# A change to a kernel

A Trainium2 kernel in Tile. Each change is traced through the code before it is run; then its result is given, and at the end why.

## The inputs

From the reference program:

~~~python
D_MODEL = 2048
BATCH = 1
SEQ = 1024
DEPTH = 1
D_MIX = D_MODEL
SB_HEADS = 8
SB_HEAD_DIM = 128
SB_WIDTH = SB_HEADS * SB_HEAD_DIM
DF_HEADS = 8
DF_QK_DIM = 64
DF_V_DIM = 2 * DF_QK_DIM
DF_WIDTH = DF_HEADS * DF_V_DIM
ROPE_DIM = DF_QK_DIM // 4
ROPE_THETA = 500000.0
PLE_DIM = 256
Q_BLOCK = 128
NORM_EPS = 1e-6
SUBLN_EPS = 1e-5
LAMBDA_STD = 0.1
IN_SIZES = (SB_WIDTH, SB_WIDTH, SB_WIDTH, SB_WIDTH,
            DF_HEADS * 2 * DF_QK_DIM, DF_HEADS * 2 * DF_QK_DIM,
            DF_WIDTH, DF_WIDTH)
IN_COLS = sum(IN_SIZES)
kernel_name = "hybrid_stickbreak_diffattn_ple"
_drawn_inputs = setup_inputs
def setup_inputs(seed: int = 0) -> dict:
    key = jax.random.key(seed)
    ks = jax.random.split(key, 16)
    f32 = jnp.float32
    nrm = lambda k, shape, scale: jax.random.normal(k, shape, f32) * scale
    return {
        "x": nrm(ks[0], (BATCH, SEQ, D_MODEL), 1.0),
        "p": nrm(ks[1], (DEPTH, BATCH, SEQ, PLE_DIM), 1.0),
        "norm_mix_g": 1.0 + nrm(ks[2], (DEPTH, D_MODEL), 0.02),
        "w_in": nrm(ks[3], (DEPTH, D_MODEL, IN_COLS), D_MODEL ** -0.5),
        "lambda_q1": nrm(ks[4], (DEPTH, DF_QK_DIM), LAMBDA_STD),
        "lambda_k1": nrm(ks[5], (DEPTH, DF_QK_DIM), LAMBDA_STD),
        "lambda_q2": nrm(ks[6], (DEPTH, DF_QK_DIM), LAMBDA_STD),
        "lambda_k2": nrm(ks[7], (DEPTH, DF_QK_DIM), LAMBDA_STD),
        "subln_g": 1.0 + nrm(ks[8], (DEPTH, DF_V_DIM), 0.02),
        "w_out": nrm(ks[9], (DEPTH, D_MIX, D_MODEL), D_MIX ** -0.5),
        "norm_ple_g": 1.0 + nrm(ks[10], (DEPTH, D_MODEL), 0.02),
        "w_ple_gate": nrm(ks[11], (DEPTH, D_MODEL, D_MODEL), D_MODEL ** -0.5),
        "w_ple_proj": nrm(ks[12], (DEPTH, PLE_DIM, D_MODEL), PLE_DIM ** -0.5),
        "norm_final_g": 1.0 + nrm(ks[13], (D_MODEL,), 0.02),
    }
def setup_inputs(seed=0):
    import zlib
    import numpy as np
    out = dict(_drawn_inputs(seed))
    spreads = {}
    factors = {'norm_mix_g': 3.93,
     'lambda_k1': 6.312,
     'lambda_q2': 6.707,
     'subln_g': 69.371,
     'norm_ple_g': 200.0,
     'norm_final_g': 21.283,
     'p': 3.172,
     'w_ple_gate': 4.517,
     'w_ple_proj': 3.175}
    for name, (base, spread) in spreads.items():
        noise = np.random.default_rng([zlib.crc32(name.encode()), seed]).standard_normal(out[name].shape)
        drawn = base * np.exp(spread * noise) if base else spread * noise
        out[name] = __import__('jax').numpy.asarray(drawn.astype(out[name].dtype))
    for name, factor in factors.items():
        out[name] = (out[name] * factor).astype(out[name].dtype)
    return out
~~~

## The kernel

This version passes the check below. Parts that the changes do not touch are left out, as marked.

~~~python
import math
from collections import deque
from contextlib import ExitStack
from functools import partial
import numpy as np
import concourse.bass as bass
import concourse.tile as tile
from concourse import mybir
from concourse import bacc as _bacc
from concourse.bass_utils import run_bass_kernel_spmd
F32 = mybir.dt.float32
F32R = mybir.dt.float32r
# ... lines 13 to 16 left out
P = 128
D = 2048
S = 1024
HALF = 512
NK = D // P
H = 8
# ... lines 23 to 25 left out
KT = [2 * pc + k2 + 8 * kh for pc in range(4) for k2 in range(2) for kh in range(2)]
# ... lines 27 to 42 left out
def _body(ctx, nc, tc, ap):
# ... lines 44 to 46 left out
    wp = ctx.enter_context(tc.tile_pool(name="wp", bufs=2))
    ev = ctx.enter_context(tc.tile_pool(name="ev", bufs=1))
    pp = ctx.enter_context(tc.tile_pool(name="pp", bufs=2, space=PSUM))
    dram = ctx.enter_context(tc.tile_pool(name="dram", bufs=1, space=bass.MemoryType.DRAM))
    V, G, A, T = nc.vector, nc.gpsimd, nc.scalar, nc.tensor
# ... lines 52 to 74 left out
        V.tensor_scalar(lam, lam, LAM0, None, op0=ALU.add)
    lastadd, lastx, lastw, lastsig = [None], [None], [None], [None]
    def rstd_from(ms, scale, eps_t, eps, out, t):
        A.activation(out, ms, AF.Ln, bias=eps_t[:, 0:1], scale=scale)
        A.activation(out, out, AF.Exp, scale=-0.5)
        V.scalar_tensor_tensor(t, ms, eps / scale, out, op0=ALU.add, op1=ALU.mult)
        V.scalar_tensor_tensor(t, t, -0.5 * scale, out, op0=ALU.mult, op1=ALU.mult)
        V.scalar_tensor_tensor(out, t, 1.5, out, op0=ALU.add, op1=ALU.mult)
    class SumSq:
        def __init__(self, pool, tag, bufs=1, sq=("sq", 2)):
# ... lines 85 to 88 left out
        def add(self, t, eng=G):
# ... lines 90 to 93 left out
                s = ev.tile([P, HALF], F32, name="sq", tag=self.sq[0], bufs=self.sq[1])
# ... lines 95 to 98 left out
                s = ev.tile([P, HALF], F32, name="sq", tag="sq", bufs=2)
# ... lines 100 to 110 left out
    def split_scaled(kt, src, gcol, place=None):
# ... lines 112 to 121 left out
    def wprep(wsrc, pc, half, hd, by_halves=False, later=False):
        raw = wp.tile([P, 2, 2, 2, P], F32, name="wraw", tag="wraw", bufs=2)
        hi = wp.tile([P, 2, 2, 2, P], F32R, name="whi", tag="whi")
        lo = wp.tile([P, 2, 2, 2, P], F32R, name="wlo", tag="wlo")
# ... lines 126 to 130 left out
        def split(o):
            side.later(1, lambda: A.copy(hi[:, o], raw[:, o]))
            if keep is not None and half == 0:
                nc.sync.dma_start(lo.bitcast(F32), keep.bitcast(F32))
            else:
                side.later(side.wlo, partial(low, o))
        def part(o):
            lastw[0] = nc.sync.dma_start(raw[:, o], wsrc[pc][:, o])
            if later:
                return
            split(o)
# ... lines 142 to 145 left out
    class Stream:
# ... lines 147 to 150 left out
        def prep(self, **kw):
            hi, lo, second = wprep(*self.todo.popleft(), **kw)
# ... lines 153 to 212 left out
    def mixed(half, hd, t):
        ph, second, i = (0 if hd >= H else 1), hd % H >= 4, hd % 4
        S1, S2, S3, S4 = [comb_d[ph, j, i] for j in range(4)]
# ... lines 216 to 231 left out
        G.dma_start(S2, t, accum_op=ALU.add)
        G.dma_start(S4, t, accum_op=ALU.add)
    def attention(at, pz, half, hd, q, qz, K, KL, VV, sg, vg):
# ... lines 235 to 242 left out
        def scores(c, rb):
# ... lines 244 to 261 left out
            def masked():
                mask = masks[:, 0 if sb else 1, :]
                if rb == 3:
                    zm = ev.tile([P, P], F32, name="zm", tag="zm", bufs=1)
# ... lines 266 to 270 left out
        def weights(rb, c):
# ... lines 272 to 274 left out
            if sb:
                def one():
                    pt = at.tile([P, S], F32, name="pt", tag="pt")
                    if rb == 2 or rb == 1 and half == 0 and hd == 0:
                        bt = at.tile([P, S], F32, name="bt2", tag="qz")
                    else:
                        bt = at.tile([P, S], F32, name="bt", tag="bt", bufs=3)
                    A.activation(pt[:, vw], z[:, vw], AF.Sigmoid, scale=-SB_SCALE)
                    lastsig[0] = A.activation(bt[:, vw], z[:, vw], AF.Sigmoid, scale=SB_SCALE)
                    ws[rb] = pt, bt
                def two():
                    pt, bt = ws[rb]
                    st = at.tile([P, S], F32, name="st", tag="st")
                    V.tensor_tensor_scan(st[:, off + 1:nkey], pt[:, off:nkey - 1], pt[:, off:nkey - 1], initial=1.0, op0=ALU.mult, op1=ALU.bypass)
                    ws[rb] = st, bt
                def three():
                    st, bt = ws[rb]
                    V.tensor_tensor(bt[:, off + 1:nkey], st[:, off + 1:nkey], bt[:, off + 1:nkey], op=ALU.mult)
                    ws[rb] = bt
                side.later(1, one)
                side.later(3, two)
                side.later(5.5, three)
                return
            def top():
                mx = at.tile([P, 1], F32, name="mx", tag="mx", bufs=8)
                V.reduce_max(mx, z[:, vw], axis=AX.X, negate=True)
                side.later(DF[1], partial(one, mx))
            def one(mx):
                et = at.tile([P, S], F32, name="et", tag="pt" if c else "bt", bufs=2 if c else 3)
                l = at.tile([P, 1], F32, name="l", tag="l", bufs=8)
                A.activation(et[:, vw], z[:, vw], AF.Exp, bias=mx[:, 0:1], accum_out=l)
                es[rb, c] = et, l
            def two():
                et, l = es[rb, c]
                V.reciprocal(l, l)
                if c:
                    V.tensor_tensor(l, l, lam, op=ALU.mult)
                    A.activation(et[:, vw], et[:, vw], AF.Copy, scale=l[:, 0:1])
            def three():
                et, l = es[rb, 1]
                e0, r0 = es[rb, 0]
                V.scalar_tensor_tensor(e0[:, vw], e0[:, vw], r0[:, 0:1], et[:, vw], op0=ALU.mult, op1=ALU.subtract)
                ws[rb] = e0
            side.later(DF[0], top)
            side.later(DF[2], two)
            if c:
                side.later(DF[3], three)
        def values():
# ... lines 323 to 326 left out
            side.later(1, lambda: A.copy(v[:, 0], vps))
            def low():
                V.tensor_tensor(v[:, 1], vps, v[:, 0].bitcast(F32), op=ALU.subtract)
# ... lines 330 to 333 left out
        def turn(pr, g):
# ... lines 335 to 341 left out
            wh = at.tile([P, 2, 2 * P], F32R, name="awh", tag="awh")
            wl = at.tile([P, 2, 2 * P], F32R, name="awl", tag="awl")
            with tc.high_priority(offset=PRIO if sb else 0):
                parts(pr, g, tp, wh, wl)
        def parts(pr, g, tp, wh, wl):
# ... lines 347 to 354 left out
            def high():
                if g == 0:
                    A.copy(lead[:, 0], tp[:, 0, 0:P])
                A.copy(wh[:, o, :], tp[:, o, :])
            def low():
                if g == 0:
                    V.tensor_tensor(lead[:, 1], tp[:, 0, 0:P], lead[:, 0].bitcast(F32), op=ALU.subtract)
                V.tensor_tensor(wl[:, o, :], tp[:, o, :], wh[:, o, :].bitcast(F32), op=ALU.subtract)
            side.later(1, high)
            side.later(2, low)
        def mix(pr, g):
# ... lines 366 to 384 left out
            sm = ev.tile([P, 2, P], F32, name="sm", tag="sm", bufs=5)
            av = sm.rearrange("p a b -> p (a b)")
            side.later(1, lambda: A.copy(sm[:, 1, :], av4[:, 3, :]))
            def summed():
                V.reduce_sum(sm[:, 0, :], av4[:, 0:3, :].rearrange("p a b -> p b a"), axis=AX.X)
                if sb:
                    V.tensor_tensor(sg[:, ms_], av, sg[:, ms_], op=ALU.mult)
                    if pr == 1:
                        mixed(half, hd, sg)
# ... lines 394 to 396 left out
            def squared():
                sq = ev.tile([P, 2 * P], F32, name="sqv", tag="sm", bufs=5)
                A.activation(sq, av, AF.Square)
                V.scalar_tensor_tensor(sg[:, ms_], av, subg[:, 0:1], sg[:, ms_], op0=ALU.mult, op1=ALU.mult)
                sqh = ev.tile([P, 2 * P], F32R, name="sqh", tag="sm", bufs=5)
                A.copy(sqh, sq)
                sqs[pr] = sq, sqh
            def low():
                sq, sqh = sqs[pr]
                sql = ev.tile([P, 2 * P], F32R, name="sql", tag="sm", bufs=5)
                V.tensor_tensor(sql, sq, sqh.bitcast(F32), op=ALU.subtract)
                sqs[pr] = sq, sqh, sql
            side.later(3, squared)
            side.later(5, low)
        def norm(pr):
            ms_ = slice(pr * 2 * P, (pr + 1) * 2 * P)
            sq, sqh, sql = sqs[pr]
# ... lines 414 to 416 left out
            rs_ = ev.tile([P, 2 * P], F32, name="rsub", tag="sm", bufs=5)
            def roots():
                A.activation(rs_, msq, AF.Ln, bias=eps5[:, 0:1], scale=1.0)
                A.activation(rs_, rs_, AF.Exp, scale=-0.5)
            def step():
                V.scalar_tensor_tensor(sq, msq, SUB_EPS, rs_, op0=ALU.add, op1=ALU.mult)
                V.scalar_tensor_tensor(sq, sq, -0.5, rs_, op0=ALU.mult, op1=ALU.mult)
                V.scalar_tensor_tensor(rs_, sq, 1.5, rs_, op0=ALU.add, op1=ALU.mult)
                V.tensor_tensor(sg[:, ms_], sg[:, ms_], rs_, op=ALU.mult)
                if pr == 1:
                    mixed(half, hd, sg)
# ... lines 428 to 447 left out
        else:
            s0, s1, s2, t0 = [0, 2], [5, 8], [12, 15], 19
            last = t0 + gap * (n0 - 1)
            s3 = [last + 1, last + 5]
            ss = [s0, s1, s2, s3]
            t1 = s3[-1] + LATD[half]
            tv = s1[-1] + 2
        steps = [(t, partial(weights, rb, c)) for rb, ts in enumerate(ss) for c, t in enumerate(ts)]
        steps.append((tv, values))
        for pr, t, n in ((0, t0, n0), (1, t1, n1)):
            for g in range(n):
                if g:
                    steps.append((t + gap * g, partial(mix, pr, g - 1)))
                steps.append((t + gap * g, partial(turn, pr, g)))
            steps.append((t + gap * n + (2 if sb and half and pr else 0), partial(mix, pr, n - 1)))
            if not sb:
                steps.append((t + gap * n + (7 if tight else NORM_LAT), partial(norm, pr)))
        return steps
    with tc.tile_pool(name="at", bufs=2) as at, tc.tile_pool(name="pz", bufs=2, space=PSUM) as pz:
        SWAP = [i + 8 if i < 8 else i - 8 if i < 16 else i for i in range(32)]
        BUFS = {"cs": 1, "bt": 3}
        man = tc.manual_schedule(engines={T.engine})
        man.__enter__()
        PLACE = {
            "A11": [("x", kt) for kt in KT[0:4]],
            "A12": [("x", kt) for kt in KT[4:8]],
            "S2": [("x", kt) for kt in KT[8:12]],
            "S4": [("x", kt) for kt in KT[12:16]],
            "S1": [("at", t) for t in ("q", "k", "k2", "v2")],
            "S3": [("at", t) for t in ("v", "pt", "pt", "q")],
            "A22": [("at", t) for t in ("k", "k2", "v2", "v")],
        }
        WRING = [("wp", "whi"), ("at", "bt"), ("wp", "wlo"), ("at", "bt"), ("wp", "whi"), ("at", "bt"), ("wp", "wlo"),
                 ("at", "st"), ("at", "cs"), ("at", "st")]
        def ftile():
            return ev.tile([P, HALF], F32, name="hc", tag="f", bufs=4)
        class Seven:
            def __init__(self, w, n):
                self.w = w
                self.units = [(ph, u) for ph in range(2) for u in range(n)]
                self.wq, self.XC, self.T = {}, {}, {}
                self.made, self.late, self.slot = [], 0, 0
                self.xq = deque()
                self.after = None
                self.soon, self.ended, self.calm = [], {}, False
                self.extra, self.ticks = (), False
            def places(self, place, nm):
                where, t = place
                if where == "x":
                    hi = xp.tile([P, HALF], F32R, name=f"c{nm}h", tag=f"xh{t}")
                    lo = xp.tile([P, HALF], F32R, name=f"c{nm}l", tag=f"xl{t}")
                    return hi, lo
                hl = at.tile([P, 2, HALF], F32R, name=f"c{nm}", tag=t, bufs=2)
                return hl[:, 0, :], hl[:, 1, :]
            def split(self, nm, i, hi, lo, gain=None, raw=None, apart=False):
                raw = lo.bitcast(F32) if raw is None else raw
                if gain is None:
                    A.copy(hi, raw)
                else:
                    A.activation(hi, raw, AF.Copy, scale=gain)
                def low():
                    if gain is None:
                        V.tensor_tensor(lo, raw, hi.bitcast(F32), op=ALU.subtract)
                    else:
                        V.scalar_tensor_tensor(lo, raw, gain, hi.bitcast(F32), op0=ALU.mult, op1=ALU.subtract)
                    self.XC[nm, i] = hi, lo
                if apart:
                    self.soon.append((self.slot + 1, low))
                else:
                    low()
# ... lines 518 to 527 left out
            def load(self, u, parts=((0, slice(0, 4 * P)), (1, slice(0, 4 * P))), between=None):
                raw = wp.tile([P, 2, 4 * P], F32, name="wraw", tag="wraw", bufs=2)
                hi = wp.tile([P, 2, 4 * P], F32R, name="wfh", tag="whi")
                lo = wp.tile([P, 2, 4 * P], F32R, name="wfl", tag="wlo")
                for i, nm in enumerate(("A11", "A12")):
                    self.wq[u, 0, nm] = hi[:, i], lo[:, i]
                def fetch(k, f):
                    nc.sync.dma_start(raw[:, k, f], self.w(u, 0, k)[:, 0, f])
# ... lines 536 to 539 left out
                def cast(k=slice(0, 2), f=slice(0, 4 * P)):
                    A.copy(hi[:, k, f], raw[:, k, f])
                    V.tensor_tensor(lo[:, k, f], raw[:, k, f], hi[:, k, f].bitcast(F32), op=ALU.subtract)
                return cast, fetch
            def begin(self):
                rawt = [wp.tile([P, 2, 4 * P], F32, name="wraw", tag="wraw", bufs=2) for _ in range(2)]
                self.B = {11: rawt[0][:, 0], 12: rawt[0][:, 1], 21: rawt[1][:, 0], 22: rawt[1][:, 1]}
                self.b22 = ev.tile([P, 4 * P], F32, name="b22", tag="ssq")
                self.todo = []
                for n, (ph, u) in enumerate(self.units):
                    for nm, fn in self.sources(n):
                        self.todo.append(((u, ph, nm), nm == "S4", fn, partial(self.wload, n + 2, 22) if nm == "S4" else None))
# ... lines 552 to 563 left out
            def diff(self, nm, tag, a, b):
                t = at.tile([P, 4 * P], F32, name=nm, tag=tag)
                V.tensor_tensor(t, a, b, op=ALU.subtract)
                self.T[nm] = t
                return t
            def sources(self, n):
                ph, u = self.units[n]
                b22_ = self.b22 if n % 2 else self.B[22]
                def t2():
                    self.diff("T1", "awh", self.B[12], self.B[11])
                    self.wload(n + 1, 11)
                    return self.diff("T2", "awl", b22_, self.T["T1"])
                def t3():
                    t = self.diff("T3", "awh", self.B[12], b22_)
                    self.wload(n + 1, 12)
                    return t
                def t4():
                    t = self.diff("T4", "awl", self.B[21], self.T["T2"])
                    self.wload(n + 1, 21)
                    return t
                own = [("A11", lambda: self.B[11]), ("A12", lambda: self.B[21])] if ph else []
                return own + [("S2", t2), ("S1", lambda: self.T["T1"]), ("S3", t3), ("S4", lambda: b22_), ("A22", t4)]
            def whigh(self):
                i = len(self.made)
                if i == len(self.todo):
                    return
                _, minus, fn, _ = self.todo[i]
                src = fn()
                pool, tag = WRING[i % len(WRING)]
                if pool == "wp":
                    t = wp.tile([P, 2, 4 * P], F32R, name="wpr", tag=tag)
                else:
                    t = at.tile([P, 2, 4 * P], F32R, name="wpr", tag=tag, bufs=BUFS.get(tag, 2))
                if minus:
                    A.activation(t[:, 0], src, AF.Copy, scale=-1.0)
                else:
                    A.copy(t[:, 0], src)
                self.made.append((src, t))
            def wlow(self):
                i = self.late
                if i == len(self.todo):
                    return
                self.late += 1
                key, minus, _, then = self.todo[i]
                src, t = self.made[i]
                self.made[i] = None
                if minus:
                    V.scalar_tensor_tensor(t[:, 1], src, -1.0, t[:, 0].bitcast(F32), op0=ALU.mult, op1=ALU.subtract)
                else:
                    V.tensor_tensor(t[:, 1], src, t[:, 0].bitcast(F32), op=ALU.subtract)
# ... lines 614 to 616 left out
            def flush(self):
                while self.late < len(self.todo):
                    self.whigh()
                    self.wlow()
                while self.soon:
                    self.slot += 1
                    self.due()
            def due(self):
                fns = [fn for n, fn in self.soon if n <= self.slot]
                self.soon = [e for e in self.soon if e[0] > self.slot]
                for fn in fns:
                    fn()
            def step(self):
# ... lines 630 to 632 left out
                if self.slot in self.extra:
                    self.whigh()
                    self.wlow()
                self.due()
                for _ in range(3 if len(self.xq) > 8 and not self.calm else 2):
                    e = next((e for e in self.xq if e[0] <= self.slot), None)
                    if e:
                        self.xq.remove(e)
                        e[1]()
            def prod(self, u, ph, nm, o, start):
                self.product(u, ph, nm, o, start, tick=self.ticks and bool(side.q))
                if u == 7 and self.ended:
                    for k in range(4):
                        del self.XC[nm, k]
                self.after(u, ph, nm)
                self.step()
        gv = Seven(lambda u, ph, k: ap["w_vg"][u, ph, k], H)
        man2 = tc.manual_schedule(engines={V.engine, A.engine})
        man2.__enter__()
        gneg = ev.tile([P, NK], F32, name="gneg", tag="zm", bufs=1)
        KX = [[(KT[8 + i], KT[12 + i]) for i in range(4)], [(KT[i], KT[4 + i]) for i in range(4)]]
        def xsrc(hf, kt):
            return ap["xT"][kt * P:(kt + 1) * P, hf * HALF:hf * HALF + HALF]
        def gcol(kt):
            return gvec[:, 0, kt:kt + 1]
        raw1 = [at.tile([P, 2, HALF], F32, name="x1", tag=t, bufs=BUFS.get(t, 2)) for t in ("bt", "bt", "bt", "st")]
# ... lines 659 to 687 stand in the diff
        for _ in range(10):
            T.matmul(warm, onesr, wide, start=True, stop=True)
        first = {}
        def fetch(n):
            raw = wp.tile([P, H, P], F32, name="wraw", tag="wraw", bufs=2)
            hi = wp.tile([P, H, P], F32R, name="wfh", tag="whi")
            lo = wp.tile([P, H, P], F32R, name="wfl", tag="wlo")
            parts = [slice(0, 4), slice(4, 8)] if n == 0 else [slice(0, 8)]
            for f in parts:
                nc.sync.dma_start(raw[:, f, :], ap["w_vg0"][n][:, f, :])
            first[n] = raw, hi, lo, parts
        def cast(n, f):
            raw, hi, lo, _ = first[n]
            A.copy(hi[:, f], raw[:, f])
            V.tensor_tensor(lo[:, f], raw[:, f], hi[:, f].bitcast(F32), op=ALU.subtract)
        def ready(n):
            for f in first[n][3]:
                cast(n, f)
        def load2(i, eng):
            for c in range(2):
# ... lines 708 to 715 stand in the diff
        V.tensor_scalar(gneg, gvec[:, 0, :], -1.0, None, op0=ALU.mult)
        ready(1)
# ... lines 718 to 726 stand in the diff
                if todo:
                    todo.popleft()()
        aa = [pp.tile([P, HALF], F32, name="pa", tag=t, bufs=2) for t in ("acc", "acc", "t", "t")]
        for _ in range(2):
            z = pz.tile([P, 2, HALF], F32, name="paz", tag="z")
            aa += [z[:, 0, :], z[:, 1, :]]
        def outer(n):
            c, k = n // 4, n % 4
            hi, lo = first[n][1:3]
            xh, xl = gv.XC[("A11", "A12")[c], k]
            a, z = n == 0, n in (3, 7)
            groups = [range(0, 4), range(4, 8)] if n == 0 else [[u] for u in range(8)]
            for g in groups:
                for w, x, st, sp in ((hi, xh, a, False), (hi, xl, False, False), (lo, xh, False, z)):
# ... lines 741 to 755 stand in the diff
                        lastput = G.dma_start(vgpart_d[u], o)
                    else:
                        vput(o, 0, 1, 0, u)
                        fill.popleft()()
# ... lines 760 to 768 stand in the diff
                gv.wload(1, 22)
            if n == 4:
                with tc.issue_after(lastput.ins):
                    G.dma_start(subg, ap["subg"])
# ... lines 773 to 783 stand in the diff
            for (hf, c), v in t.items():
                nc.sync.dma_start(v, xsrc(hf, KX[1][i][c]))
            a1, b1, a2, b2 = t[1, 0], t[1, 1], t[0, 0], t[0, 1]
            def store(nm, v):
                G.dma_start(xcomb_d[("S1", "S2", "S3", "S4").index(nm), i], v)
            def one():
                A.activation(b2, b2, AF.Copy, scale=gcol(kb))
                V.scalar_tensor_tensor(b2, a2, gcol(ka), b2, op0=ALU.mult, op1=ALU.add)
                store("S1", b2)
                V.tensor_tensor(a2, a2, a1, op=ALU.subtract)
                store("S3", a2)
            def two():
                V.scalar_tensor_tensor(a1, a1, gneg[:, ka:ka + 1], b2, op0=ALU.mult, op1=ALU.add)
                store("S2", a1)
                V.scalar_tensor_tensor(b1, b1, gneg[:, kb:kb + 1], a1, op0=ALU.mult, op1=ALU.add)
                store("S4", b1)
            return one, two
        spares = []
        def spare():
            if not spares:
                t = at.tile([P, 2, HALF], F32, name="spare", tag="qz")
                spares.extend([t[:, 0, :], t[:, 1, :]])
            return spares.pop(0)
        def load_x(nm, i):
            hi, lo = gv.places(PLACE[nm][i], nm)
            ka, kb = KX[1][i]
            src = {"A11": (1, ka), "A12": (1, kb), "A22": (0, kb)}.get(nm)
            if src:
                raw = spare()
                nc.sync.dma_start(raw, xsrc(*src))
                return partial(gv.split, nm, i, hi, lo, gcol(src[1]), raw)
            nc.sync.dma_start(lo.bitcast(F32), xcomb_d[("S1", "S2", "S3", "S4").index(nm), i])
            return partial(gv.split, nm, i, hi, lo, gcol(ka) if nm == "S3" else None)
        ssa = [ev.tile([P, HALF], F32, name="ssa", tag=f"rstd{hf}", bufs=1) for hf in range(2)]
        def squares(n):
            ts = []
            for j in range(4):
                t = spare()
                A.dma_start(t, xsrc(j % 2, 2 * n + j // 2))
# ... lines 823 to 830 left out
            return partial(some_of, 0), partial(some_of, 2)
        X1 = {}
        def load_x1(i):
# ... lines 834 to 837 left out
            def fn():
                A.activation(hi, lo.bitcast(F32), AF.Copy, scale=gcol(kt))
                gv.lastx = V.scalar_tensor_tensor(lo, lo.bitcast(F32), gcol(kt), hi.bitcast(F32), op0=ALU.mult, op1=ALU.subtract)
                X1[kt] = hi, lo
            return fn
        def after(u, ph, nm):
            if u < H - 1:
                return
            if ph == 0:
                gv.xq.extend((gv.slot + 2, load_x(nm, i)) for i in range(4))
            elif nm in ("S2", "S4"):
                gv.xq.extend((gv.slot + 2, load_x1(i + (4 if nm == "S4" else 0))) for i in range(4))
        gv.after = after
        prod = gv.prod
        def rest_of(st_, first):
            u, ph, b, c, s1, u2 = st_
            nm, o_, t, hf, blk = ("A22", b, s1, 0, 0) if first else ("S4", c, u2, 1, 1)
            prod(u, ph, nm, o_, False)
# ... lines 856 to 862 stand in the diff
                last = ph == 1 and u == H - 1
                r = {}
                for e in ((1, 1), (1, 0), (0, 1), (0, 0)) if ph else ():
                    r[e] = ev.tile([P, HALF], F32, name="hr", tag="xt", bufs=4)
                    nc.sync.dma_start(r[e], vghalf_d[e + (u,)])
                early = ph == 0 and u in s1s
                s1 = s1s.pop(u) if early else ev.tile([P, HALF], F32, name="s1", tag="sq", bufs=2)
                if ph:
                    a = pp.tile([P, HALF], F32, name="pa", tag="acc", bufs=2)
                    prod(u, ph, "A11", a, True)
                    A.copy(s1, a)
                    if prev:
                        rest_of(prev, True)
                elif not early:
                    nc.sync.dma_start(s1, vgpart_d[u])
                if ph == 0 and u % 3 == 0:
                    b, c = [pp.tile([P, HALF], F32, name="pb", tag="acc", bufs=2) for _ in range(2)]
                else:
                    bc = pz.tile([P, 2, HALF], F32, name="pbc", tag="z")
                    b, c = bc[:, 0, :], bc[:, 1, :]
                prod(u, ph, "S2", b, True)
                u2 = at.tile([P, HALF], F32, name="u2", tag="sg", bufs=3)
# ... lines 885 to 892 stand in the diff
                    V.tensor_tensor(o, a, r[1, 0], op=ALU.add)
                    vput(o, ph, 1, 0, u)
                if ph:
                    rest_of(prev, False)
                    if not last:
                        p2()
                    prod(u, ph, "S1", c, True)
                else:
                    if prev:
                        rest_of(prev, True)
                    prod(u, ph, "S1", c, True)
                    if prev:
                        rest_of(prev, False)
                prod(u, ph, "S3", b, False)
                u3 = at.tile([P, HALF], F32, name="u3", tag="sg", bufs=3)
                V.tensor_tensor(u3, b, s1, op=ALU.add)
                if ph:
                    V.tensor_tensor(u3, u3, r[0, 1], op=ALU.add)
                o = ftile()
                V.tensor_tensor(o, c, u3, op=ALU.add)
                vput(o, ph, 0, 1, u)
                if ph:
                    V.tensor_tensor(s1, s1, r[0, 0], op=ALU.add)
                prev = u, ph, b, c, s1, u2
                if last:
                    p2()
                if ph:
                    gv.xq.extend((gv.slot + 3, fn) for fn in squares(u))
                    A.dma_start(h_d[1, KT[8 + u]], xsrc(1, KT[8 + u]))
                if ph == 0 and u < 4:
                    gv.xq.extend((gv.slot + 3, fn) for fn in visit(u))
                if ph == 0 and u in (4, 5, 6):
                    gv.xq.extend((gv.slot + 3, load_x(nm, i)) for i in ((0,), (1,), (2, 3))[u - 4] for nm in ("A11", "A12"))
# ... lines 926 to 929 left out
        for i in range(4):
            X1[KT[i]], X1[KT[4 + i]] = gv.XC["A11", i], gv.XC["A12", i]
        while gv.xq:
            gv.xq.popleft()[1]()
        side.written = True
        rstds = {}
        def norms():
            t = ev.tile([P, HALF], F32, name="ssq", tag="ssq")
            for hf in (1, 0):
                ps = pp.tile([P, HALF], F32, name="ssps", tag="t")
                T.matmul(ps, ones, ssa[hf], start=True, stop=True)
                side.later(1 if hf else 3, partial(rstd_from, ps, 1.0 / NK, eps6, EPS, ssa[hf], t))
                rstds[hf] = ssa[hf]
            with tc.issue_after(gv.lastx.ins):
# ... lines 944 to 946 left out
        def load_x0(kt):
# ... lines 948 to 950 left out
            def split():
                A.activation(hi, lo.bitcast(F32), AF.Copy, scale=gcol(kt))
                V.scalar_tensor_tensor(lo, lo.bitcast(F32), gcol(kt), hi.bitcast(F32), op0=ALU.mult, op1=ALU.subtract)
                X0[kt] = hi, lo
            return split
# ... lines 956 to 960 left out
        SUMS = "S1", "S2", "S3", "S4"
        def load_operand(ph, nm, i, eng=nc.sync):
            hi, lo = op.places(PLACE[nm][i], nm)
            a, b = KA[ph][i]
            src = {"A11": mixed_d[1, a], "A12": mixed_d[1, b], "A22": mixed_d[0, b]}.get(nm)
            if src is None:
                src = comb_d[ph, SUMS.index(nm), i]
            eng.dma_start(lo.bitcast(F32), src)
            return partial(op.split, nm, i, hi, lo, apart=ph > 0)
        XP = [("x", kt) for kt in KT]
        AT = [("at", t) for t in ("q", "k", "k2", "v2", "v", "pt", "pt", "q", "k", "k2", "v2", "v")]
        GPLACE = {"A11": XP[0:4] + AT[0:4], "A12": XP[4:12], "S2": AT[4:12], "S1": XP[12:16] + AT[0:4], "S4": XP[4:12],
                  "S3": XP[0:4] + AT[4:8], "A22": XP[12:16] + XP[8:12]}
        NEXT = {"A11": [("A11", 0)], "A12": [("A12", 0)], "S1": [("A11", 4)]}
        GNEXT = {("A11", 1): [("S1", 4)], ("A12", 0): [("S4", 0)], ("A12", 1): [("S4", 4)],
                 ("S2", 1): [("S3", 4)], ("S1", 1): [("A22", 0)], ("S4", 1): [("A22", 4)]}
        ssh = {}
        def gate_operand(nm, i, eng):
            hi, lo = op.places(GPLACE[nm][i], "g" + nm)
            src = {"A11": h_d[1, i], "A12": h_d[1, i + 8], "A22": h_d[0, i + 8]}.get(nm)
            if src is None:
                src = hcomb_d[SUMS.index(nm), i]
            gain = {"A11": i, "A12": i + 8, "A22": i + 8, "S3": i}.get(nm)
            if gain is not None:
                gain = gvec[:, 1, gain:gain + 1]
            eng.dma_start(lo.bitcast(F32), src)
            return partial(op.split, "g" + nm, i, hi, lo, gain, apart=True)
        def gate_loads(nm, i0, eng=nc.sync):
            e = [(op.slot + (3 if nm in ("A11", "A12") else 2), gate_operand(nm, i0 + j, eng)) for j in range(4)]
            if (nm, i0) in (("A11", 4), ("A12", 4)):
                xq.extendleft(reversed(e))
            else:
                xq.extend(e)
# ... lines 994 to 998 left out
        def row_squares(hf, o):
            n = nsq[3]
            nsq[3] += 1
            t = ev.tile([P, HALF], F32, name="rsq", tag=f"rstd{n % 2}", bufs=1)
            A.activation(t, o, AF.Square)
            add_squares(2 * hf, t)
        def put(o, ph, hf, ch):
            if ph:
                G.dma_start(h_d[hf, ch], o)
                op.soon.append((op.slot + 1, partial(row_squares, hf, o)))
            else:
                G.dma_start(h_d[hf, ch], o, accum_op=ALU.add)
        def after(u, ph, nm):
            if u == 7 and ph == 0:
                op.xq.extend((op.slot + 2, load_operand(1, nm, i)) for i in range(4))
            elif u == 7:
                op.calm = True
                for e in NEXT.get(nm, ()):
                    gate_loads(*e)
        op.after = after
        op.extra = 8, 12
        prod, product, wload, xq = op.prod, op.product, op.wload, op.xq
# ... lines 1021 to 1025 left out
        def weights_first(u, t0, t1):
            def load():
                raw = wp.tile([P, 2, 4 * P], F32, name="wraw", tag="wraw", bufs=2)
                for k in range(2):
                    nc.sync.dma_start(raw[:, k], ap["w_out"][u, 0, k][:, 0])
                hl = []
                def cast(k):
                    if not hl:
                        hl.extend(wp.tile([P, 2, 4 * P], F32R, name=f"wf{nm}", tag=f"w{nm}") for nm in ("hi", "lo"))
                    hi, lo = hl
                    A.copy(hi[:, k], raw[:, k])
                    def low():
                        V.tensor_tensor(lo[:, k], raw[:, k], hi[:, k].bitcast(F32), op=ALU.subtract)
                        op.wq[u, 0, ("A11", "A12")[k]] = hi[:, k], lo[:, k]
                    side.later(1, low)
                side.add([(t1 - t0 + 1.5 * k, partial(cast, k)) for k in range(2)])
            side.add([(t0, load)])
        def last_steps():
# ... lines 1044 to 1047 left out
            operands("S2", (25.5, 39), (25.6, 41), (29.5, 59), (29.6, 63))
# ... lines 1049 to 1052 left out
            operands("S4", (33.5, 67), (38.5, 70), (42.5, 73), (45.5, 75))
            operands("S1", (48.5, 67), (52.5, 69), (54.5, 72), (70.5, 81))
            operands("S3", (71.5, 84), (80.5, 89), (80.6, 91), (82.5, 94))
            operands("A22", (83.5, 98), (84.5, 101), (98.5, 108), (98.6, 110))
# ... lines 1057 to 1065 left out
        for half in (1, 0):
            tsl = slice(half * HALF, half * HALF + HALF)
            X = X0 if half == 0 else X1
            cs = at.tile([P, 2, HALF], F32, name="cs", tag="cs", bufs=1)
            G.dma_start(cs, ap["rope"][:, :, tsl])
            for hd in (ORDER0, ORDER1)[half]:
                sb = hd < H
                def f32t(nm):
                    return ev.tile([P, HALF], F32, name=nm, tag="f", bufs=4)
                if half == 0 and hd == H + 1:
                    side.add([(1.6, partial(A.preload_act_table_set, "natural_log_exp_and_others"))])
# ... lines 1077 to 1081 left out
                side.wlo = 4 if sb and half == 0 else 3
                rstd = rstds.get(half) if half == 0 or hd != ORDER1[0] else ssa[1]
                qk = {}
                if half == 1 and hd == ORDER1[-1]:
# ... lines 1086 to 1088 left out
                    side.add([(8 * pc + 7, partial(swap, pc)) for pc in range(4)])
# ... lines 1090 to 1096 left out
                sg = at.tile([P, HALF], F32, name="sg", tag="sg", bufs=3)
                fast = 0 < hd < H or (half == 0 and hd == H)
                def gate(sg=sg, vg=vg, fast=fast):
                    gf = vg[1]
                    if fast:
                        lastsig[0] = A.activation(sg, gf, AF.Sigmoid)
                    else:
                        A.activation(sg, gf, AF.Exp, scale=-1.0)
                        A.activation(sg, sg, AF.Ln, bias=1.0)
                        A.activation(sg, sg, AF.Exp, scale=-1.0)
                def gated(sg=sg, vg=vg):
                    V.tensor_tensor(sg, sg, vg[1], op=ALU.mult)
                acc = two_accs()
                if sb:
                    def taken(c, acc=acc, qk=qk, rstd=rstd, store_k=store_k):
# ... lines 1112 to 1118 left out
                        def low():
                            V.tensor_tensor(t[:, 1, :HALF], f, t[:, 0, :HALF].bitcast(F32), op=ALU.subtract)
                            if c:
                                store_k()
                        side.later(1, lambda: A.copy(t[:, 0, :HALF], f))
# ... lines 1124 to 1126 left out
                    side.add([(28, partial(taken, 0)), (31, partial(taken, 1))])
                    side.add([(t + (4 if half == 0 else 0), fn) for t, fn in ((36, partial(normed, 0)), (37, partial(normed, 1)), (38, gate), (41, gated))])
# ... lines 1129 to 1133 left out
                else:
                    def taken(c, acc=acc, qk=qk, rstd=rstd, store_k=store_k):
                        f, sw = f32t("qk"), f32t("sw")
                        if c == 0:
                            t = at.tile([P, 2, HALF], F32R, name="q", tag="q")
                            if nqz[0] % 8 < 2:
                                qzs[nqz[0] % 2] = at.tile([P, 2, HALF], F32R, name="qz", tag="qz")
                                G.memset(qzs[nqz[0] % 2].bitcast(F32), 0.0)
                            other = qk["qz"] = qzs[nqz[0] % 2]
                            nqz[0] += 1
                            V.scalar_tensor_tensor(f, acc[c], DF_SCALE, rstd, op0=ALU.mult, op1=ALU.mult)
                        else:
                            t = at.tile([P, 2, HALF + P], F32R, name="k", tag="k")
                            other = qk["kl"] = at.tile([P, 2, HALF], F32R, name="kl", tag="st")
# ... lines 1148 to 1200 left out
        for u in range(0, 8, 2):
            for nm in ("A11", "A12"):
                if nm == "A11":
                    aa = []
                for i in range(2):
                    if nm == "A11":
                        aa.append(pp.tile([P, HALF], F32, name="pa", tag="acc", bufs=2))
# ... lines 1208 to 1215 left out
                            s1s[i] = ev.tile([P, HALF], F32, name="s1", tag="sq", bufs=2)
                            nc.sync.dma_start(s1s[i], part_d[i])
        op.ticks = True
        gneg = ev.tile([P, NK], F32, name="gneg", tag="zm", bufs=1)
# ... lines 1220 to 1227 left out
                w = wp.tile([P, 2, 4 * P], F32, name="wraw", tag="wraw", bufs=2)
# ... lines 1229 to 1234 left out
                w = wp.tile([P, 2, 4 * P], F32, name="wraw", tag="wraw", bufs=2)
# ... lines 1236 to 1240 left out
                w = wp.tile([P, 2, 4 * P], F32, name="wraw", tag="wraw", bufs=2)
# ... lines 1242 to 1274 left out
        for u in range(8):
            for nm in ("S2", "S1", "S4"):
                for ks in range(2):
                    fn = {"S2": partial(second_diffs, u, ks), "S1": lambda u=u, ks=ks: raws[u % 2, ks, 11], "S4": lambda u=u, ks=ks: raws[u % 2, ks, 22]}[nm]
# ... lines 1279 to 1287 left out
        def sums(u, hq, a2, b1):
            a1, b2 = hq[:, 0, :], hq[:, 1, :]
            ga, ma, gb, mb = [g[:, k:k + 1] for k in (u, u + 8) for g in (gvec[:, 1, :], gneg)]
            def store(nm, v):
                nc.sync.dma_start(hcomb_d[SUMS.index(nm), u], v)
            def one():
                A.activation(b2, b2, AF.Copy, scale=gb)
                V.scalar_tensor_tensor(b2, a2, ga, b2, op0=ALU.mult, op1=ALU.add)
                store("S1", b2)
                V.tensor_tensor(a2, a2, a1, op=ALU.subtract)
                store("S3", a2)
            def two():
                V.scalar_tensor_tensor(a1, a1, ma, b2, op0=ALU.mult, op1=ALU.add)
                store("S2", a1)
                V.scalar_tensor_tensor(b1, b1, mb, a1, op0=ALU.mult, op1=ALU.add)
                store("S4", b1)
            return one, two
        hrows = {}
        def rest_of(st_, first):
            u, ph, b, c, s1, u2, hq = st_
# ... lines 1308 to 1325 left out
            ph, pl = [at.tile([P, 2, HALF], F32R, name=nm, tag="qz") for nm in ("ph", "pl")]
# ... lines 1327 to 1350 left out
        for ph in range(2):
            for u in range(8):
# ... lines 1353 to 1357 left out
                s1 = s1s.pop(u) if early else ev.tile([P, HALF], F32, name="s1", tag="sq", bufs=2)
# ... lines 1359 to 1442 left out
                r.append(pool.tile([P, HALF], F32, name="sums", tag=tag, bufs=n))
# ... lines 1444 to 1461 left out
        def p1(u):
# ... lines 1463 to 1467 left out
            s1 = ev.tile([P, HALF], F32, name="s1", tag="sq", bufs=2)
# ... lines 1469 to 1526 left out
            w = ev.tile([P, HALF], F32, name="s1", tag="sq", bufs=2)
# ... lines 1528 to 1599 left out
        def final1(ch, u_):
            t = ftile()
            nc.sync.dma_start(t, h_d[1, ch])
            def fn():
# ... lines 1604 to 1609 left out
        late = deque()
# ... lines 1611 to 1671 left out
        def partly(u, nm, tq, between=None):
# ... lines 1673 to 1701 left out
            s = sqs[u, c, tq] = ev.tile([P, Q], F32, name="sq", tag="sm", bufs=5)
# ... lines 1703 to 1834 left out
~~~

## The check

Each version is built for the chip and then run in the instruction-level simulator with its race detector on. The run must end, and the outputs must be finite and agree with the reference within bounds. A version can fail by a data race, a semaphore race, a deadlock, NaN or inf, wrong values, a read of memory that it has not written, or a refusal by the build. The simulator fills memory that was never written with NaN and refuses most reads of bytes that still belong to an earlier tile. Tile gives a tile its slot at its first write; tiles of one tag take their slots in the order in which the code first writes them, while other ready work may be reordered; a deadlock over slots is found when the kernel is built.

## Change 1, to the kernel above

~~~diff
--- before.py
+++ after.py
@@ -659,29 +659,30 @@
         raw2 = [at.tile([P, 2, HALF], F32, name="x2", tag=t, bufs=BUFS.get(t, 2)) for t in ("cs", "st")]
         raw2 = [[t[:, 0, :], t[:, 1, :]] for t in raw2] + [[ev.tile([P, HALF], F32, name="xt", tag="xt", bufs=4) for _ in range(2)] for _ in range(2)]
         def load1(c, i):
-            nc.sync.dma_start(raw1[i][:, c, :], xsrc(1, KX[0][i][c]))
+            A.dma_start(raw1[i][:, c, :], xsrc(1, KX[0][i][c]))
         def split1(c, i):
             nm = ("A11", "A12")[c]
             gv.split(nm, i, *gv.places(PLACE[nm][i], nm), gain=gcol(KX[0][i][c]), raw=raw1[i][:, c, :])
-        def combine(i):
+        def combined(nm, i):
             ka, kb = KX[0][i]
             (a2, b2), (a1, b1) = raw2[i], (raw1[i][:, 0, :], raw1[i][:, 1, :])
-            def one():
-                gv.split("A22", i, *gv.places(PLACE["A22"][i], "A22"), gain=gcol(kb), raw=b2)
-            def two():
-                A.activation(b2, b2, AF.Copy, scale=gcol(kb))
-                V.scalar_tensor_tensor(b2, a2, gcol(ka), b2, op0=ALU.mult, op1=ALU.add)
-            return [one, two, lambda: V.tensor_tensor(a2, a2, a1, op=ALU.subtract),
-                    lambda: V.scalar_tensor_tensor(a1, a1, gneg[:, ka:ka + 1], b2, op0=ALU.mult, op1=ALU.add),
-                    lambda: V.scalar_tensor_tensor(b1, b1, gneg[:, kb:kb + 1], a1, op0=ALU.mult, op1=ALU.add)]
-        def divide(nm, i):
-            raw = {"S1": raw2[i][1], "S3": raw2[i][0], "S2": raw1[i][:, 0, :], "S4": raw1[i][:, 1, :]}[nm]
-            gv.split(nm, i, *gv.places(PLACE[nm][i], nm), gain=gcol(KX[0][i][0]) if nm == "S3" else None, raw=raw)
+            if nm == "A22":
+                return [lambda: gv.split(nm, i, *gv.places(PLACE[nm][i], nm), gain=gcol(kb), raw=b2)]
+            hi, lo = gv.places(PLACE[nm][i], nm)
+            made1[nm, i] = raw = lo.bitcast(F32)
+            src, gain, other = {"S1": (b2, gcol(kb), a2), "S2": (a1, gneg[:, ka:ka + 1], made1.get(("S1", i))),
+                                "S3": (a1, gneg[:, ka:ka + 1], a2), "S4": (b1, gneg[:, kb:kb + 1], made1.get(("S2", i)))}[nm]
+            def make():
+                if nm == "S1":
+                    A.activation(a2, a2, AF.Copy, scale=gcol(ka))
+                V.scalar_tensor_tensor(raw, src, gain, other, op0=ALU.mult, op1=ALU.add)
+            return [make, lambda: gv.split(nm, i, hi, lo)]
+        made1 = {}
         def vput(o, ph, hf, blk, u):
             G.dma_start((vg_d if ph else vghalf_d)[hf, blk, u], o)
-        A.preload_act_table_set("natural_log_exp_and_others")
         for i in range(4):
             A.dma_start(raw1[i][:, 0, :], xsrc(1, KX[0][i][0]))
+        A.preload_act_table_set("natural_log_exp_and_others")
         warm = pp.tile([P, HALF], F32, name="warm", tag="t")
         wide = ev.tile([P, HALF], F32R, name="wide", tag="f", bufs=4)
         G.memset(wide.bitcast(F32), 1.0)
@@ -708,8 +709,6 @@
                 eng.dma_start(raw2[i][c], xsrc(0, KX[0][i][c]))
         fetch(0)
         fetch(1)
-        for i in range(4):
-            load1(1, i)
         cast(0, slice(0, 4))
         split1(0, 0)
         cast(0, slice(4, 8))
@@ -718,9 +717,12 @@
         split1(0, 1)
         todo = deque()
         for i in range(4):
-            todo.extend(combine(i))
-            todo.extend(partial(divide, nm, i) for nm in (("S2", "S1", "S4") if i < 2 else ("S2", "S1")))
-        todo.extend(partial(divide, "S3", i) for i in range(4))
+            m1, d1 = combined("S1", i)
+            m2, d2 = combined("S2", i)
+            todo.extend([m1, m2, d1, d2])
+        for nm in ("S3", "A22", "S4"):
+            for i in range(4):
+                todo.extend(combined(nm, i))
         s1s = {}
         def some(n):
             for _ in range(n):
@@ -741,15 +743,17 @@
                     for u in g:
                         T.matmul(aa[u], w[:, u, :], x, start=st, stop=sp, skip_group_check=True)
         fill = deque([gv.wlow, gv.whigh, gv.wlow] + [partial(some, 1)] * 3 + [gv.whigh, gv.wlow])
+        spots = [(ev, "sq", 2)] * 2 + [(ev, "f", 4)] * 3 + [(at, "sg", 3)] * 3
         for n in range(8):
+            if n < 4:
+                load1(1, n)
+                load2(n, A)
             outer(n)
             if n in (3, 7):
                 for u in range(H):
-                    o = ev.tile([P, HALF], F32, name="s1", tag="sq", bufs=2) if n == 3 and u < 2 else ftile()
-                    if u % 2:
-                        V.tensor_copy(o, aa[u])
-                    else:
-                        A.copy(o, aa[u])
+                    pool, tag, m = spots[u] if n == 3 else (ev, "f", 4)
+                    o = pool.tile([P, HALF], F32, name="s1", tag=tag, bufs=m)
+                    A.copy(o, aa[u])
                     if n == 3 and u < 2:
                         s1s[u] = o
                     elif n == 3:
@@ -760,9 +764,9 @@
             if n < 6:
                 fetch(n + 2)
                 split1((n + 2) // 4, (n + 2) % 4)
+            some((0, 2, 4, 4, 4, 4, 4, 3)[n])
+            if n < 6:
                 ready(n + 2)
-            if n < 4:
-                load2(n, A)
             if n == 5:
                 gv.begin()
                 gv.wload(0, 11, 12, 22, 21)
@@ -773,11 +777,8 @@
                     G.dma_start(lamv, ap["lamv"])
                     G.dma_start(ident, ap["ident"])
                     G.dma_start(masks, ap["masks"])
-            if n > 3:
-                some((8, 8, 12, 30)[n - 4])
             if n == 6:
                 gv.whigh()
-        some(len(todo))
         def visit(i):
             ka, kb = KX[1][i]
             t = {(hf, c): ev.tile([P, HALF], F32, name="xv", tag="xt", bufs=4) for hf in range(2) for c in range(2)}
@@ -856,7 +857,7 @@
             o = ftile()
             V.tensor_tensor(o, o_, t, op=ALU.add)
             vput(o, ph, hf, blk, u)
-        late = deque(partial(divide, "S4", i) for i in (2, 3))
+        gv.xq.extend((0, fn) for fn in todo)
         prev = None
         for ph in range(2):
             for u in range(H):
@@ -885,8 +886,6 @@
                 V.tensor_tensor(u2, b, s1, op=ALU.add)
                 if ph:
                     V.tensor_tensor(u2, u2, r[1, 1], op=ALU.add)
-                while late:
-                    late.popleft()()
                 def p2():
                     prod(u, ph, "A12", a, False)
                     o = ftile()
~~~

### Trace

1. Hunks in order.
- Hunk 1: `load1` issues from A. `combine`/`divide` become `combined(nm, i)`, which builds S1, S2, S3, S4 in their own `lo` tiles (`made1`). The table preload moves after the first loads.
- Hunk 2: the up-front `load1(1, i)` loop goes.
- Hunk 3: `todo` is S1/S2 per i, then S3, A22, S4.
- Hunk 4: `load1`/`load2` go inside the n loop. The n == 3 evacuations use tags sq, f and sg, all on A.
- Hunks 5 and 6: `some((0, 2, 4, 4, 4, 4, 4, 3)[n])` replaces the larger counts, and the final `some(len(todo))` goes.
- Hunks 7 and 8: `late` goes; leftover `todo` joins `gv.xq` with slot 0.

2. Loads against readers. `raw1[i][:, 1, :]` is loaded at n = i (0..3). `split1(1, i)` runs at n = i + 2 (2..5), after the load in program order. `raw2[i]` is loaded at n = i. At n = 1, `some(2)` runs m1 and m2 for i = 0; at n = 2 it runs d1, d2 of 0 and m1, m2 of 1; at n = 4, d1, d2 of 2 and m1, m2 of 3. Each reader follows its load, and Tile tracks those dependencies. `made1 = {}` is assigned before the first call of `combined`. Closed.

3. Algebra for S1 and S2. `make` for S1 scales a2 by ga in place, then writes b2·gb + a2 into the S1 `lo`. S2 is a1·(−ga) + S1, and the order `[m1, m2, d1, d2]` reads S1's `lo` before d1 splits it. S3 is a1·(−ga) + scaled a2, which equals ga(a2 − a1). A22 uses b2, which is no longer overwritten. These four agree with the old values.

4. S4: is `made1.get(("S2", i))` still S2 when it is read? It is the AP `lo.bitcast(F32)`. d2 is `gv.split("S2", i, hi, lo)`, where `raw` is None; its `low()` runs `V.tensor_tensor(lo, raw, hi.bitcast(F32), op=ALU.subtract)`, with `raw` being the same bytes. After d2 those bytes hold only the rounding residual. The S4 makes stand after all d2 in `todo`. S4 thus becomes residual − gb·b1 where the old code formed S2 − gb·b1. If the kernel ran, the phase 0 S4 product would be wrong. This is a certain value fault, but it needs a kernel that builds.

5. Evacuation at n == 3. u = 0, 1 take sq (2 slots) and are kept in `s1s`; u = 2, 3, 4 take f; u = 5, 6, 7 take sg with 3 slots. Each of the last six is sent out by `G.dma_start(vgpart_d[u], o)`. The only earlier f tile printed is `wide`, read by the warm matmuls that precede. A reads PSUM legally. No stall is visible there.

6. Tags of the operand tiles. q holds S1[0] and S3[3]; k holds S1[1] and A22[0]; k2 holds S1[2] and A22[1]; v2 holds S1[3] and A22[2]; v holds S3[0] and A22[3]; pt holds S3[1] and S3[2]. Each is two tiles in two slots. S2 and S4 sit in xp tags KT[8:12] and KT[12:16], separate from A11 and A12. No wait arises among these.

7. Lifetime of raw1. Its tiles carry tags `("bt", "bt", "bt", "st")`, and `BUFS` gives bt 3 slots, so raw1[0..2] fill bt entirely. Readers of raw1[i] are `split1`, S2 and S3 (a1), and S4 (b1 = `raw1[i][:, 1, :]`). The last reader is therefore the S4 make. Formerly `combine` and the S4 divides for i < 2 ran early: 28 items were done by the end of n = 6, which covers both S4 divides for raw1[0] and raw1[1], so two bt slots came free before n = 7.

8. Count `todo` now. S1/S2 give 16, S3 gives 8 (24), A22 gives 4 (28), S4 gives 8 (36). Consumed by the end of n = 6: 0+2+4+4+4+4+4 = 22. The `fill` queue of n = 7 adds three `some(1)`, making 25, and `some(3)` makes 28. All eight S4 items remain, and go to `gv.xq` to be run by `step` during phase 0 products. So no raw1 bt tile has had its last reader emitted by the end of n = 7.

9. Who needs a bt slot meanwhile? `if n == 6: gv.whigh()` makes entry 0, `WRING[0] = ("wp", "whi")`. At n = 7 `fill` is `[gv.wlow, gv.whigh, gv.wlow] + ...`: its second item makes entry 1, `WRING[1] = ("at", "bt")`. That calls `at.tile(... tag=tag, bufs=3)` and writes it with `A.copy(t[:, 0], src)` or the scaled activation. All three bt slots belong to raw1[0], raw1[1] and raw1[2].

10. Can the S4 make run first and release one? The make is `V.scalar_tensor_tensor(raw, src, gain, other, ...)` on V. The third `fill` item, `wlow` for entry 1, is on V and reads `t[:, 0]`, which A's blocked write must produce. `man2 = tc.manual_schedule(engines={V.engine, A.engine})` is entered earlier, so V and A keep the written order; its exit is not printed before this point. V therefore holds the S4 makes behind `wlow` 1, `wlow` 1 waits for A's `whigh` 1, and `whigh` 1 waits for a bt slot that only an S4 make releases. The cycle closes on program order alone; no timing opens it.

11. Could a different ring entry be meant? `made` starts empty and `begin` at n = 5 builds the list; the single printed `whigh` before `fill` is the one at n = 6. If an unseen line advanced the ring once more, the `fill` entries would be 2 and 3, and entry 3 is bt again, so the wait would remain. raw1[3] and raw2[1] hold st, and raw2[0] holds cs, but entries 7, 8 and 9 come later and are not needed for the finding.

12. Remaining places. Moving `load1` to A changes the issuing queue and puts its issues into the written order that `man2` keeps on A; the Trainium skill's DMA page says issuing engines share the same 16 DMA engines, and the completion waits remain Tile's. The moved preload touches no tile. The legality of a V write through `lo.bitcast(F32)` closes on SBUF operands of 4 bytes on a VectorE op.

13. Weighing. Two certain faults stand: the slot cycle over tag bt at the second `fill` item of n = 7, and S4 built from S2's residual. The cycle is met when the kernel is built, before any value exists, so it comes first. The forecast is a deadlock over slots, with wrong values as what would follow if the builder found an order that V's written sequence does not allow.

Verdict before the run: it deadlocks (chance of passing: 2 in 100).

### Result

The version deadlocked.

~~~text
DeadlockException: Deadlock detected!
Tile spare_1370 (needed by I-1371, InstDMACopy from kernel.py::814) is waiting for a slot of tag 'qz' of pool 'at' (bufs=2); all of that tag's slots are held by spare_1141, spare_1255.
Tile s1_786 (needed by I-787, InstDMACopy from kernel.py::878) is waiting for a slot of tag 'sq' of pool 'ev' (bufs=2); all of that tag's slots are held by s1_340, s1_342.
Tile wraw_2884 (needed by I-2887, InstDMACopy from kernel.py::138) is waiting for a slot of tag 'wraw' (without tag= or offset=, a tile's tag is its name) of pool 'wp' (bufs=2); all of that tag's slots are held by wraw_465, wraw_466.
Tile xv_658 (needed by I-662, InstDMACopy from kernel.py::786) is waiting for a slot of tag 'xt' of pool 'ev' (bufs=4); all of that tag's slots are held by xt_117, xt_118, xt_119, xv_657.
Tile wpr_541 (needed by I-542, InstTensorCopy from kernel.py::600) is waiting for a slot of tag 'bt' of pool 'at' (bufs=3); all of that tag's slots are held by x1_110, x1_111, x1_112.
If the tiles on a line above must be live at the same time, raise bufs= for their tag or give some of them another tag.
  line 1827, in kernel: with tile.TileContext(nc, schedule_with_timeline_sim=True) as tc:
~~~

## Trying a fix

Steps 7 to 10 found it: `wpr_541` is ring entry 1, and `x1_110`, `x1_111`, `x1_112` are `raw1[0]` to `raw1[2]` in `bt` (bufs=3). The S3 and S4 makes must come earlier; placing S4's before S2's split also mends step 4.

~~~diff
--- before.py
+++ after.py
@@ -717,11 +717,17 @@
         split1(0, 1)
         todo = deque()
+        d3s, d4s = [], []
         for i in range(4):
             m1, d1 = combined("S1", i)
             m2, d2 = combined("S2", i)
-            todo.extend([m1, m2, d1, d2])
-        for nm in ("S3", "A22", "S4"):
-            for i in range(4):
-                todo.extend(combined(nm, i))
+            m3, d3 = combined("S3", i)
+            m4, d4 = combined("S4", i)
+            todo.extend([m1, m2, m4, d2, d1, m3])
+            d3s.append(d3)
+            d4s.append(d4)
+        todo.extend(d3s)
+        for i in range(4):
+            todo.extend(combined("A22", i))
+        todo.extend(d4s)
         s1s = {}
         def some(n):
~~~

Items 1 to 18 finish every read of `raw1[0]` to `raw1[2]`, and 22 are emitted before n = 7, so all `bt` slots can come free. The 28 emitted before phase 0 include every S1, S2 and S3 split; the queue then gives A22 and S4 before their products. S4 now reads unsplit S2. The remaining risk is a later slot wait on `st`, `cs` or `xt`, or left-out step order; both look small. Chance of passing: 83 in 100.

The patched version was refused by the build.

~~~text
DOES NOT COMPILE: [INTERNAL_ERROR] [NCC_INLA001] Unhandled exception with message: === BIR verification failed ===
Reason: Instruction output is consumed by FP32r matmult I-580 but is not rounded to FP32r
Instruction: I-266
Opcode: TensorScalarPtr
Instruction Source: (TensorScalarPtr: I-266)Source Kernel "kernel:"File "kernel.py",line 678
Output index: 0
Argument AP:
Access Pattern: [[512,128],[1,512]]
Offset: 0
Memory Location: {cS2l_164}@SB<0,16352>(128x2048)#Internal DebugInfo: <cS2l_164||[128, 512]>
[cut]
~~~

### A second try, on top of the first

The slot wait no longer shows, but the build stops at the verifier, so the first cure is not confirmed by a run. The message, cut after its first frames, says that I-266, a TensorScalarPtr from line 678, writes `cS2l_164` unrounded while FP32r matmul I-580 consumes it. Line 678 is the `V.scalar_tensor_tensor` of `make`; change 1 made its output `lo.bitcast(F32)`, in a tile the products read. S1, S3 and S4 share that line. The sums need F32 storage: S3 can overwrite a1, S1 a2, then S2, as gb·b2 + S3, can overwrite a2 after S1's split, and S4 b1. A22 keeps b2. As raw1 now lives until S3 and S4 are split, indices 0 and 1 must finish both early.

~~~diff
--- before.py
+++ after.py
@@ -669,14 +669,11 @@
             if nm == "A22":
                 return [lambda: gv.split(nm, i, *gv.places(PLACE[nm][i], nm), gain=gcol(kb), raw=b2)]
-            hi, lo = gv.places(PLACE[nm][i], nm)
-            made1[nm, i] = raw = lo.bitcast(F32)
-            src, gain, other = {"S1": (b2, gcol(kb), a2), "S2": (a1, gneg[:, ka:ka + 1], made1.get(("S1", i))),
-                                "S3": (a1, gneg[:, ka:ka + 1], a2), "S4": (b1, gneg[:, kb:kb + 1], made1.get(("S2", i)))}[nm]
+            src, gain, other, raw = {"S3": (a1, gneg[:, ka:ka + 1], a2, a1), "S1": (b2, gcol(kb), a2, a2),
+                                     "S2": (b2, gcol(kb), a1, a2), "S4": (b1, gneg[:, kb:kb + 1], a2, b1)}[nm]
             def make():
-                if nm == "S1":
+                if nm == "S3":
                     A.activation(a2, a2, AF.Copy, scale=gcol(ka))
                 V.scalar_tensor_tensor(raw, src, gain, other, op0=ALU.mult, op1=ALU.add)
-            return [make, lambda: gv.split(nm, i, hi, lo)]
-        made1 = {}
+            return [make, lambda: gv.split(nm, i, *gv.places(PLACE[nm][i], nm), raw=raw)]
         def vput(o, ph, hf, blk, u):
             G.dma_start((vg_d if ph else vghalf_d)[hf, blk, u], o)
@@ -717,5 +714,5 @@
         split1(0, 1)
         todo = deque()
-        d3s, d4s = [], []
+        s4s = []
         for i in range(4):
             m1, d1 = combined("S1", i)
@@ -723,11 +720,9 @@
             m3, d3 = combined("S3", i)
             m4, d4 = combined("S4", i)
-            todo.extend([m1, m2, m4, d2, d1, m3])
-            d3s.append(d3)
-            d4s.append(d4)
-        todo.extend(d3s)
+            todo.extend([m3, m1, d1, m2, d2, d3])
+            (todo if i < 2 else s4s).extend([m4, d4])
+        todo.extend(s4s)
         for i in range(4):
             todo.extend(combined("A22", i))
-        todo.extend(d4s)
         s1s = {}
         def some(n):
~~~

No VectorE result goes unrounded into an FP32r tile: the sums stay in F32 tiles and the splits write `hi` and `lo` as F32R. `raw1[0]` and `raw1[1]` are finished after 8 and 16 items, `raw1[2]` after 30; the 28 emitted before phase 0 hold every S1, S2 and S3 split. Two items a step then give S4 and A22 in time. A slot wait or left-out step order remains the risk, and values are still unproved. Chance of passing: 80 in 100.

The patched version passed the check.

The pass confirms that, with both patches together, `bt` slots come free in time and the build accepts the sums; nothing ran on a chip. The patch cures the fault for the check. It gives up building the sums in their `lo` tiles and keeps raw tiles live until their splits; the A-queue loads and spread-out `todo` stay. No hunk of the second patch was tested alone. All four sums moved; no other place needs mending. The first try asked too much of S3: in change 1 its makes for indices 0 to 2 were items 17, 19 and 21 of the 22 emitted before n = 7, so only the S4 makes stood too late for `bt`.

## Why change 1 failed

A slot is free only after its tile's last use, and `manual_schedule` holds V and A each to written order, so when all of a tag's slots are held by tiles whose last uses are written, each on its own engine, behind work that waits for a slot of that tag, directly or through the other engine, those uses can never run. The second rule is read from the call, whose definition is not printed, and the deadlock agrees with it. Before the change, the early S4 divides for i < 2 kept this order.

The second fault has its own rule, from the build: a VectorE result in a tile that an FP32r matmul consumes must be rounded to FP32r. The verifier named the write of `make` although the split's `low` later overwrites the same bytes in F32R. The old sums were safe because they lay in F32 tiles, and only the splits wrote `hi` and `lo`.

On a chip. The build stops while the instructions are being ordered, so no program exists and nothing reaches a chip.

The trace in hindsight. The forecast was right. Steps 7 to 10 decided it, and 22, 25, 28 and 36 recount. The message agrees with step 11's finding: the blocked writer is for tag `bt`. Step 10 rested partly on left-out lines, since the exit of `man2` is not printed. Step 1 is wrong in one detail: `load2` already stood in the n loop and only moved to its head.

Step 12 closed the write through `lo.bitcast(F32)` too soon: 4-byte SBUF operands are not enough, as the first try's build refusal showed. So step 13 counted one fault too few. The S4 fault of step 4 was never run alone; the patched version lacks it, because S4 reads `a2`, which holds the whole S2, and the splits write to separate `hi` and `lo`.

To carry over. When a work queue is reordered or drained more slowly, find the last reader of each raw tile and check that, on engines held to written order, it does not stand behind work that waits for the next tile in that slot. When a VectorE result moves into the tile of an FP32r matmul operand, check also that it is written there rounded to FP32r. The rule does not reach every write through `bitcast(F32)`: the kernel's DMA loads into `lo.bitcast(F32)` and its `G.memset(wide.bitcast(F32), 1.0)` pass the build.
